# A change to a kernel

A Trainium2 kernel in raw Bass for eight cores. Each change is traced through the code before it is run; then its result is given, and at the end why.

## The inputs

From the reference program:

~~~python
D_MODEL = 1024
BATCH = 1
SEQ = 2048
DEPTH = 1
N_MIXERS = 3
D_FF = 4 * D_MODEL
RMS_EPS = 1e-6
NEG_INF = -1e30
NUM_BUCKETS = 32
REL_MAX_DISTANCE = 2048
DA_HEAD_DIM = 64
DA_HEADS = D_MODEL // (2 * DA_HEAD_DIM)
DA_Q_BLOCK = 128
LRU_WIDTH = D_MODEL
LRU_BLOCK_WIDTH = 256
LRU_BLOCKS = LRU_WIDTH // LRU_BLOCK_WIDTH
CONV_WIDTH = 4
LRU_C = 8.0
DIL_HEAD_DIM = 64
DIL_HEADS = D_MODEL // DIL_HEAD_DIM
DIL_PATTERNS = ((128, 1), (512, 4), (2048, 16))
DIL_GROUPS = len(DIL_PATTERNS)
BAND_BLOCK = 128
N_BIAS_COLS = 2 * DA_HEADS
kernel_name = 'hybrid_diffattn_rglru_dilated_adaln'
_drawn_inputs = setup_inputs
def setup_inputs(seed: int = 0) -> dict:
    key = jax.random.key(seed)
    ks = iter(jax.random.split(key, 40))
    n_a = len(range(0, DEPTH, N_MIXERS))
    n_b = len(range(1, DEPTH, N_MIXERS))
    n_c = len(range(2, DEPTH, N_MIXERS))
    D, W = D_MODEL, LRU_WIDTH
    def nrm(shape, scale):
        return jax.random.normal(next(ks), shape, jnp.float32) * scale
    def gain(shape):
        return 1.0 + nrm(shape, 0.05)
    inp = {}
    inp['x'] = nrm((BATCH, SEQ, D), 1.0)
    inp['c'] = nrm((BATCH, D), 1.0)
    inp['rel_bias'] = nrm((NUM_BUCKETS, N_BIAS_COLS), 0.5)
    inp['w_ada'] = nrm((DEPTH, D, 6 * D), 0.5 * D ** -0.5)
    inp['b_ada'] = nrm((DEPTH, 6 * D), 0.02)
    inp['norm_mix'] = gain((DEPTH, D))
    inp['norm_mlp'] = gain((DEPTH, D))
    inp['mlp_w1'] = nrm((DEPTH, D, D_FF), D ** -0.5)
    inp['mlp_w2'] = nrm((DEPTH, D_FF, D), D_FF ** -0.5)
    inp['da_w_qkv'] = nrm((n_a, D, 3 * D), D ** -0.5)
    inp['da_w_o'] = nrm((n_a, D, D), D ** -0.5)
    inp['da_q_gain'] = gain((n_a, DA_HEAD_DIM))
    inp['da_k_gain'] = gain((n_a, DA_HEAD_DIM))
    inp['da_lam_q1'] = nrm((n_a, DA_HEAD_DIM), 0.1)
    inp['da_lam_k1'] = nrm((n_a, DA_HEAD_DIM), 0.1)
    inp['da_lam_q2'] = nrm((n_a, DA_HEAD_DIM), 0.1)
    inp['da_lam_k2'] = nrm((n_a, DA_HEAD_DIM), 0.1)
    inp['da_sub_gain'] = gain((n_a, 2 * DA_HEAD_DIM))
    inp['lru_w_in'] = nrm((n_b, D, 2 * W), D ** -0.5)
    inp['lru_conv_w'] = nrm((n_b, CONV_WIDTH, W), CONV_WIDTH ** -0.5)
    inp['lru_conv_b'] = nrm((n_b, W), 0.02)
    inp['lru_w_x'] = nrm((n_b, LRU_BLOCKS, LRU_BLOCK_WIDTH, LRU_BLOCK_WIDTH), LRU_BLOCK_WIDTH ** -0.5)
    inp['lru_b_x'] = nrm((n_b, W), 0.02)
    inp['lru_w_a'] = nrm((n_b, LRU_BLOCKS, LRU_BLOCK_WIDTH, LRU_BLOCK_WIDTH), LRU_BLOCK_WIDTH ** -0.5)
    inp['lru_b_a'] = nrm((n_b, W), 0.02)
    a_c = jax.random.uniform(next(ks), (n_b, W), jnp.float32, minval=0.9, maxval=0.999)
    a0 = a_c ** (1.0 / LRU_C)
    inp['lru_a_param'] = jnp.log(a0) - jnp.log1p(-a0)
    inp['lru_w_out'] = nrm((n_b, W, D), W ** -0.5)
    inp['dil_w_qkv'] = nrm((n_c, D, DIL_GROUPS * 3 * D), D ** -0.5)
    inp['dil_w_o'] = nrm((n_c, D, D), D ** -0.5)
    inp['dil_q_gain'] = gain((n_c, DIL_HEAD_DIM))
    inp['dil_k_gain'] = gain((n_c, DIL_HEAD_DIM))
    return inp
def setup_inputs(seed=0):
    import zlib
    import numpy as np
    out = dict(_drawn_inputs(seed))
    spreads = {}
    factors = {'norm_mix': 8.0,
     'da_q_gain': 8.0,
     'da_k_gain': 8.0,
     'da_lam_q1': 8.0,
     'da_lam_k1': 28.46,
     'da_lam_q2': 8.0,
     'da_lam_k2': 8.0,
     'da_sub_gain': 4.732,
     'norm_mlp': 3.26}
    for name, (base, spread) in spreads.items():
        noise = np.random.default_rng([zlib.crc32(name.encode()), seed]).standard_normal(out[name].shape)
        drawn = base * np.exp(spread * noise) if base else spread * noise
        out[name] = __import__('jax').numpy.asarray(drawn.astype(out[name].dtype))
    for name, factor in factors.items():
        out[name] = (out[name] * factor).astype(out[name].dtype)
    return out
~~~

## The kernel

This version passes the check below. Parts that the changes do not touch are left out, as marked.

~~~python
import itertools
import math
from contextlib import ExitStack
import concourse.bass as bass
import numpy as np
from concourse import mybir
F32 = mybir.dt.float32
F32R = mybir.dt.float32r
ALU = mybir.AluOpType
ACT = mybir.ActivationFunctionType
CORES = 8
P = 128
# ... lines 13 to 18 left out
BANK = 512
# ... lines 20 to 156 left out
def keep_busy(nc, keep, ps, n):
    for _ in range(n):
        nc.tensor.matmul(ps, keep.ones[:], keep.ident[:], start=True, stop=True)
def project(nc, ins, keep, scr, shared):
# ... lines 161 to 206 left out
    with ExitStack() as ctx:
# ... lines 208 to 245 left out
        ps_t = [pb(f"ps_q{i}", [P, BANK]) for i in range(2)]
# ... lines 247 to 343 left out
        with nc.Block() as block:
# ... lines 345 to 450 left out
            def _(act):
# ... lines 452 to 467 left out
                def bias_row(n):
                    w = min(BANK, DIAG - n * BANK)
                    act.wait_ge(row_mm, n + 1)
                    nc.scalar.copy(row[:, n * BANK:n * BANK + w], ps_t[n % 2][0:2 * HEADS, 0:w]).then_inc(row_ok, 1)
# ... lines 472 to 493 left out
                def x_deviations(n):
                    act.wait_ge(root_mm, n + 1)
                    at = slice(n * GN, n * GN + GN) if n < GROUPS else slice(TOKENS, TOKENS + TILES)
                    nc.scalar.activation(root[:, at], ps_t[0][:, at], ACT.Sqrt, bias=keep.eps[:], scale=1.0 / D
# ... lines 498 to 511 left out
                def gained(u):
# ... lines 513 to 515 left out
                    nc.scalar.activation(done[:, u.n % 2], ps_t[u.of_kind % 2][:], ACT.Copy, scale=gain[:]
# ... lines 517 to 569 left out
                for u in units[TOKENS - 1:]:
# ... lines 571 to 592 left out
                    if u.n == LAST_V + 5:
                        act.wait_ge(lam_mm, 1)
                        nc.scalar.activation(lam[:, 2:4], ps_b[:, 0:2], ACT.Exp).then_inc(exp_a, 1)
                        nc.scalar.copy(kn[0:6 * DB, 0:P], ps_t[0][0:6 * DB, 0:P]).then_inc(exp_a, 1)
# ... lines 597 to 829 left out
            def _(pe):
                def bias_row(n):
# ... lines 832 to 835 left out
                    for part, r in enumerate((rel_hi, rel_lo)):
                        mm = nc.tensor.matmul(ps_t[n % 2][0:2 * HEADS, 0:w], r[:], hot_r[:, n % 2, 0:w],
# ... lines 838 to 862 left out
                def square_sums(g):
# ... lines 864 to 866 left out
                    for k in range(GN):
                        at = g * GN + k
                        mm = nc.tensor.matmul(ps_t[0][:, at:at + 1], summed(g)[:, k * P:(k + 1) * P], keep.one[:],
                                              start=True, stop=True)
                    mm.then_inc(root_mm, 1)
                def own_square_sums():
                    pe.wait_ge(own_ok, GROUPS)
                    pe.wait_ge(xsd_ok, GROUPS)
                    for t in range(TILES):
                        at = TOKENS + t
                        mm = nc.tensor.matmul(ps_t[0][:, at:at + 1], own_sum[:, t], keep.one[:], start=True, stop=True)
                    mm.then_inc(root_mm, 1)
                def gates_and_lambda():
                    pe.wait_ge(mod_d, 6)
                    pe.wait_ge(qk_ok, units[LAST_V - 1].of_kind + 1)
                    nc.tensor.transpose(ps_t[0][0:6 * DB, 0:P], keep.mod[:], keep.ident[:])
# ... lines 883 to 930 left out
                def transposes(u):
# ... lines 932 to 937 left out
                    for k in range(BANK // P):
                        at = slice(k * P, (k + 1) * P)
                        mm = nc.tensor.transpose(ps_t[u.of_kind % 2][:, at], kn[:, at], square)
# ... lines 941 to 951 left out
                keep_busy(nc, keep, ps_t[0][:, 0:P], 8)
# ... lines 953 to 989 left out
def attend(nc, ins, keep, scr, shared, ahead, o_all, dens):
    KB = S // P
    KC = S // BANK
    QB = BANK // P
    CH = [(1, c) for c in range(KC)] + [(0, c) for c in range(HALF // BANK)]
    WEIGHTS = [(t, c) for c in range(HALF // BANK) for t in (1, 0)] + [(1, c) for c in range(HALF // BANK, KC)]
    LAST = {c: n for n, (t, c) in enumerate(WEIGHTS)}
    N = len(CH)
    T1 = KC
    STEPS = HEADS * N
    AHEAD = 2
    BEHIND = N + 1
# ... lines 1002 to 1008 left out
    assert SUMS_AT > BEHIND + ROOT_HEADS * N - 1 + VAR_AT
    WO_HI_AT = [STEPS - 5, STEPS - 4]
    WO_LO_AT = [STEPS - 4, STEPS - 3]
    def stored_values(eng):
        for i in range(2):
            eng.wait_ge(shared.done_out[i], 16 * (len(projection_units()) // 2))
    def head_at(n, after):
        h = (n - after) // N - 1
        return [h] if (n - after) % N == 0 and 0 <= h < HEADS else []
# ... lines 1018 to 1023 left out
    with ExitStack() as ctx:
# ... lines 1025 to 1032 left out
        low = sb("low", [P, 2, 2, N])
# ... lines 1034 to 1037 left out
        ps_t = [pb(f"ps_t{i}", [P, BANK]) for i in range(2)]
# ... lines 1039 to 1065 left out
        with nc.Block() as block:
            @block.sync
            def _(sp):
                def load_qk(h):
                    if h >= 2:
                        sp.wait_ge(s_mm, N * (h - 1))
                    shared.load_q(sp, scr, h)
                    shared.load_k(sp, scr, h)
                def load_bias(h):
                    if h >= 2:
                        sp.wait_ge(add_ok, 2 * N * (h - 1))
                    shared.load_bias(sp, scr, h)
                def load_wo(half):
                    sp.wait_ge(add_ok, 2 * N * (HEADS - 1 + half))
                    for h in range(HALF_HEADS):
                        sp.dma_start(shared.wo_raw[half][:, h], wo_v[half * HALF_HEADS + h]
                                     ).then_inc(shared.wo_in[half * HALF_HEADS + h], 16)
                def load_v(h):
                    for half in range(2):
                        if h >= 2:
                            sp.wait_ge(pv_mm, KC * (h - 2) + KC // 2 * (half + 1))
                        shared.load_v(sp, scr, h, half)
                stored_values(sp)
                load_v(1)
                load_qk(2)
                for h in range(1, HEADS):
                    if h + 1 < HEADS:
                        load_bias(h + 1)
                    if h == HEADS - 1:
                        load_wo(0)
                    if h > 1:
                        load_v(h)
                    if h + 2 < HEADS:
                        load_qk(h + 2)
                load_wo(1)
                sp.wait_ge(shared.gates_out, 2 * 16)
                for n, gate in enumerate((shared.gate1, ahead.gate2)):
                    sp.dma_start(gate[:], scr.gates[n:n + 1].to_broadcast([P, D])).then_inc(shared.gates_in, 16)
            @block.tensor
            def _(pe):
                def scores(n):
                    h, i = divmod(n, N)
                    tile, c = CH[i]
                    if i == 0:
                        pe.wait_ge(q_in[h % 2], 16 * (h // 2 + 1))
                        pe.wait_ge(k_in[h % 2], 16 * (h // 2 + 1))
                    if n >= 2:
                        pe.wait_ge(add_ok, 2 * (n - 1))
                    cols = slice(tile * P, (tile + 1) * P)
                    keys = slice(c * BANK, (c + 1) * BANK)
                    for m in range(2):
                        at = slice(m * HD, (m + 1) * HD)
                        mm = nc.tensor.matmul(ps_s[n % 2][:, m], q[at, h % 2, cols], shared.k[h % 2][at, keys],
                                              start=True, stop=True)
                    mm.then_inc(s_mm, 1)
                def transposes(n):
                    h, i = divmod(n, N)
                    pe.wait_ge(comb_ok, n + 1)
                    if n >= 2:
                        pe.wait_ge(p_ok, n - 1)
                    tile, c = WEIGHTS[i]
                    start = place(tile, c).start
                    for k in range(QB):
                        at = start + k * P
                        rows = seen(tile, c * QB + k)
                        mm = nc.tensor.transpose(ps_t[n % 2][:, k * P:k * P + rows],
                                                 sc[0:rows, h % 2, 0, at:at + P], keep.ident[0:rows, 0:rows])
                    mm.then_inc(t_mm, 1)
                def values(n):
                    h, i = divmod(n, N)
                    c = WEIGHTS[i][1]
                    if LAST[c] != i:
                        return
                    pe.wait_ge(p_ok, n + 1)
                    pe.wait_ge(v_in[h % 2][c // (KC // 2)], 16 * (h // 2 + 1))
                    if h >= 2 and c == 0:
                        pe.wait_ge(var_out, h - 1)
                    for kb in range(c * QB, (c + 1) * QB):
                        cols = slice(0, OWN - kb * (P // CORES))
                        mm = nc.tensor.matmul(ps_o[h % 2][:, cols], shared.values_of(h)[:, kb], p[:, kb, cols], start=(kb == 0),
                                              stop=(kb == KB - 1))
                    mm.then_inc(pv_mm, 1)
                def mean_square(h):
                    pe.wait_ge(osq_ok, h + 1)
                    for t in range(TILES):
                        mm = nc.tensor.matmul(ps_o[h % 2][:, t:t + 1], o_sq[:, t * P:(t + 1) * P], keep.mean_e[:], start=True,
                                              stop=True)
                    mm.then_inc(var_mm, 1)
                def spread_roots():
# ... lines 1155 to 1162 stand in the diff
                    n = s - BEHIND
                    if 0 <= n < STEPS:
# ... lines 1165 to 1170 stand in the diff
                        mean_square(h)
                    if s == SPREAD_AT:
                        spread_roots()
                        keep_busy(nc, keep, ps_s[1][:, 0, 0:P], 8)
            @block.scalar
            def _(act):
                def exponential(h, tile, m):
                    i1 = T1 if tile else N
                    act.wait_ge(add_ok, 2 * (h * N + i1))
                    s = sc[:, h % 2, m, 0:S] if tile else sc[:, h % 2, m, S:S + HALF]
                    total = den1[:, h % 2, tile:tile + 1] if m else dens[:, tile, h:h + 1]
                    nc.scalar.activation(s, s, ACT.Exp, bias=low[:, h % 2, m, i1 - 1:i1], scale=-1.0,
                                         accum_out=total).then_inc(exp_ok, 1)
                def weights(n):
                    h, i = divmod(n, N)
                    tile, c = WEIGHTS[i]
                    act.wait_ge(t_mm, n + 1)
                    if h:
                        act.wait_ge(pv_mm, KC * (h - 1) + c + 1)
                    rows, at = seen(tile, c * QB), (TILES - 1 - tile) * P
                    nc.scalar.copy(p[:, c * QB:(c + 1) * QB, at:at + rows],
                                   ps_t[n % 2][:].rearrange("p (k q) -> p k q", q=P)[:, :, 0:rows]).then_inc(p_ok, 1)
                def output(h):
                    act.wait_ge(pv_mm, KC * (h + 1))
                    for t in range(TILES):
                        at = (TILES - 1 - t) * P
                        a = nc.scalar.copy(o_all[:, h, t * P:(t + 1) * P], ps_o[h % 2][:, at:at + P])
                    a.then_inc(o_ok, 1)
                def square(h):
                    act.wait_ge(o_ok, h + 1)
                    if h:
                        act.wait_ge(var_mm, h)
                    nc.scalar.activation(o_sq[:], o_all[:, h], ACT.Square).then_inc(osq_ok, 1)
                def variance(h):
                    act.wait_ge(var_mm, h + 1)
                    nc.scalar.copy(shared.var[:, h], ps_o[h % 2][:, 0:TILES]).then_inc(var_out, 1)
                def output_weights_hi(h):
                    act.wait_ge(shared.wo_in[h], 16)
                    act.wait_ge(s_mm, N * (HEADS - 1))
                    nc.scalar.copy(shared.wo_part(0, h), shared.wo_raw[0][:, h]).then_inc(wohi_ok, 1)
                def roots():
                    act.wait_ge(var_ok, 1)
                    nc.scalar.activation(shared.var[:, rooted], shared.var[:, rooted], ACT.Sqrt).then_inc(osd_ok, 1)
                def normed_hi():
                    act.wait_ge(on_ok, 1)
                    nc.scalar.copy(head_cols(shared.o_hi, 0), head_cols(o_all, 0)).then_inc(ohi_ok, 1)
                for s in range(END):
                    h, i = divmod(s, N)
                    if i == 0 and 0 < h <= HEADS:
                        exponential(h - 1, 0, 1)
                        exponential(h - 1, 0, 0)
                    if i >= T1 and h < HEADS:
                        exponential(h, 1, T1 + 1 - i)
                    n = s - BEHIND
                    if 0 <= n < STEPS:
                        weights(n)
                    for h in head_at(n, OUT_AT):
                        output(h)
                    for h in head_at(n, SQUARE_AT):
                        square(h)
                    for h in head_at(n, VAR_AT):
                        variance(h)
                    if s in WO_HI_AT:
                        output_weights_hi(WO_HI_AT.index(s))
                    if s == ROOTS_AT:
                        roots()
                    if s == NORM_LO_AT:
                        normed_hi()
            @block.gpsimd
            def _(pool):
                def output_weights_lo(h):
                    pool.wait_ge(wohi_ok, h + 1)
                    nc.gpsimd.tensor_tensor(shared.wo_part(1, h), shared.wo_raw[0][:, h], f32(shared.wo_part(0, h)),
                                            ALU.subtract).then_inc(wolo_ok, 1)
                for h in range(len(WO_LO_AT)):
                    output_weights_lo(h)
            @block.vector
            def _(dve):
                def add_bias(n, m):
                    h, i = divmod(n, N)
                    tile, c = CH[i]
                    if m == 1:
                        dve.wait_ge(s_mm, n + 1)
                        if i == 0:
                            dve.wait_ge(b_in[h % 2], 16 * (h // 2 + 1))
                        if h >= 2:
                            dve.wait_ge(t_mm, N * (h - 2) + WEIGHTS.index((tile, c)) + 1)
                    first = i in (0, T1)
                    if not first:
                        dve.wait_ge(add_ok, 2 * n - 1 + (1 - m))
                    x0 = (HALF if tile == 0 else 0) + c * BANK
                    nc.vector.tensor_tensor_reduce(sc[:, h % 2, m, place(tile, c)], ps_s[n % 2][:, m],
                                                   shared.bias[h % 2][:, m, x0:x0 + BANK], 1.0,
                                                   FAR if first else low[:, h % 2, m, i - 1:i], ALU.add, ALU.min,
                                                   low[:, h % 2, m, i:i + 1]).then_inc(add_ok, 1)
                def weigh(n):
                    h, i = divmod(n, N)
                    tile = WEIGHTS[i][0]
                    dve.wait_ge(exp_ok, 2 * (TILES * h + i) + 2)
                    nc.vector.reciprocal(coef[:, i, 0:1], den1[:, h % 2, tile:tile + 1]).then_inc(rec_ok, 1)
                def weigh_on(n):
                    h, i = divmod(n, N)
                    tile = WEIGHTS[i][0]
                    dve.wait_ge(rec_ok, TILES * h + i + 1)
                    nc.vector.scalar_tensor_tensor(out=coef[:, i, 1:2], in0=dens[:, tile, h:h + 1],
                                                   scalar=keep.neg_lambda[:], in1=coef[:, i, 0:1], op0=ALU.mult,
                                                   op1=ALU.mult).then_inc(coef_ok, 1)
                def combine(n):
                    h, i = divmod(n, N)
                    tile, c = WEIGHTS[i]
                    if i < TILES:
                        dve.wait_ge(coef_ok, TILES * h + i + 1)
                    a, b = sc[:, h % 2, 0, place(tile, c)], sc[:, h % 2, 1, place(tile, c)]
                    nc.vector.scalar_tensor_tensor(out=a, in0=b, scalar=coef[:, 1 - tile, 1:2], in1=a, op0=ALU.mult,
                                                   op1=ALU.add).then_inc(comb_ok, 1)
                def mean_squares():
                    den = dens[:].rearrange("p t h -> p h t")
                    nc.vector.scalar_tensor_tensor(out=shared.den_sq[:], in0=den, scalar=EPS, in1=den, op0=ALU.mult,
                                                   op1=ALU.mult).then_inc(den_ok, 1)
                    dve.wait_ge(den_ok, 1)
                    dve.wait_ge(var_out, ROOT_HEADS)
                    nc.vector.tensor_tensor(shared.var[:, rooted], shared.var[:, rooted], shared.den_sq[:, rooted], ALU.add
                                            ).then_inc(var_ok, 1)
                def root_reciprocals():
                    dve.wait_ge(osd_ok, 1)
                    nc.vector.reciprocal(shared.var[:, rooted], shared.var[:, rooted]).then_inc(ors_ok, 1)
                    dve.wait_ge(ors_ok, 1)
                    dve.wait_ge(t_mm, N * (HEADS - 1))
                def normed():
                    dve.wait_ge(rs_mm, 1)
                    o = head_cols(o_all, 0)
                    nc.vector.scalar_tensor_tensor(out=o, in0=o, scalar=keep.sub_gain[:], in1=ps_n, op0=ALU.mult,
                                                   op1=ALU.mult).then_inc(on_ok, 1)
                def normed_lo():
# ... lines 1305 to 1314 stand in the diff
                        weigh(n)
                    if s < STEPS:
                        add_bias(s, 0)
                    if first:
                        weigh_on(n)
                    if 0 <= n < STEPS:
                        combine(n)
                    if s == SUMS_AT:
                        mean_squares()
                    if s == DIAGONALS_AT:
                        root_reciprocals()
                        roots_as_diagonals(nc, keep, shared, 0).then_inc(odg_ok, 1)
                    if s == NORM_AT:
                        normed()
                    if s == NORM_LO_AT:
                        normed_lo()
def head_cols(a, g):
    return a[:, g * GH:(g + 1) * GH].rearrange("p h q -> p (h q)")
def roots_as_diagonals(nc, keep, shared, g):
    ident = keep.ident[:].rearrange("p (b n) -> p b n", b=1)
    roots = shared.var[:, g * GH:(g + 1) * GH].rearrange("p h t -> p (h t)").rearrange("p (b n) -> p b n", n=1)
    return nc.vector.tensor_tensor(shared.o_dg[:, g % 2].rearrange("p (b n) -> p b n", n=P),
                                   ident.to_broadcast([P, GH * TILES, P]), roots.to_broadcast([P, GH * TILES, P]), ALU.mult)
class Ahead:
    RAWS = 2
    def place(self, nc, ctx, ins):
        def sb(name, shape, dt=F32):
            return ctx.enter_context(nc.sbuf_tensor(name, shape, dt))
        def sem(name):
            return ctx.enter_context(nc.semaphore(name))
        self.w2_raw = sb("w2_raw", [P, self.RAWS, FB, D])
        self.h_hi = sb("h2_hi", [P, DB, OWN], F32R)
        self.h_lo = sb("h2_lo", [P, DB, OWN], F32R)
        self.w1_in = [sem(f"w1_in{i}") for i in range(self.RAWS)]
        self.w2_in = [sem(f"w2_in{i}") for i in range(self.RAWS)]
        self.w1hi_ok = sem("w1hi_ok")
        self.w1lo_ok = sem("w1lo_ok")
        self.w2hi_ok = sem("w2hi_ok")
        self.w2lo_ok = sem("w2lo_ok")
        self.w1_v = ins["mlp_w1"][0].rearrange("(b p) f -> p b f", p=P)
        self.w2_v = ins["mlp_w2"][0].rearrange("(b p) n -> p b n", p=P)
    def load_w1(self, sp, i):
        sp.dma_start(self.w1_raw[:, i % self.RAWS], self.w1_v[:, :, i * FC:(i + 1) * FC]).then_inc(
            self.w1_in[i % self.RAWS], 16)
    def load_w2(self, sp, i):
        sp.dma_start(self.w2_raw[:, i % self.RAWS], self.w2_v[:, i * FB:(i + 1) * FB]).then_inc(
            self.w2_in[i % self.RAWS], 16)
def mix(nc, keep, o_all, dens, shared, ins, ahead):
    GROUPS = HEADS // GH
    LAST = 5
    HB = DB // 2
    halves = [slice(n * BANK, (n + 1) * BANK) for n in range(D // BANK)]
    with ExitStack() as ctx:
        def sb(name, shape, dt=F32):
            return ctx.enter_context(nc.sbuf_tensor(name, shape, dt))
        def pb(name, shape):
            return ctx.enter_context(nc.psum_tensor(name, shape, F32))
        def sem(name):
            return ctx.enter_context(nc.semaphore(name))
        shared.wo_lo.append(sb("wo_lo1", [P, HALF_HEADS, D], F32R))
        hf = shared.hf
        xn, gy = shared.xn, shared.gy
        o_hi, o_lo = shared.o_hi, shared.o_lo
        gate1 = shared.gate1
        var = shared.var[:, HEADS - GH:]
        st = sb("st", [P, TILES, 2])
        ps_y = [pb(f"ps_y{t}", [P, D]) for t in range(TILES)]
        ps_n = [pb(f"ps_n{i}", [P, BANK]) for i in range(2)]
        ps_g = [pb(f"ps_g{i}", [P, BANK]) for i in range(2)]
        x_in = sem("xo_in")
        wohi_ok = sem("wohi1_ok")
        wolo_pool = sem("wolo_pool")
        wolo_dve = sem("wolo_dve")
        var_ok = sem("last_var_ok")
        osd_ok = sem("last_osd_ok")
        ors_ok = sem("last_ors_ok")
        odg_ok = sem("last_odg_ok")
        rs_mm = sem("last_rs_mm")
        on_ok = sem("last_on_ok")
        ohi_ok = sem("last_ohi_ok")
# ... lines 1395 to 1410 left out
        with nc.Block() as block:
# ... lines 1412 to 1549 left out
            def _(pe):
# ... lines 1551 to 1592 left out
                keep_busy(nc, keep, ps_n[0][:, 0:P], 10)
                transposes(1)
                keep_busy(nc, keep, ps_n[0][:, 0:P], 10)
# ... lines 1596 to 1736 left out
        keep = Persist(nc, ctx)
# ... lines 1738 to 1779 left out
~~~

## The check

Each version is built for the chip and then run in the instruction-level simulator with its race detector on. The run must end, and the outputs must be finite and agree with the reference within bounds. A version can fail by a data race, a semaphore race, a deadlock, NaN or inf, wrong values, a read of memory that it has not written, or a refusal by the build. The simulator fills memory that was never written with NaN and refuses most reads of bytes that still belong to an earlier tile. The race detector takes semaphore waits and drains, with what follows from them, as order. Queue order serves between TensorE's matmuls and transposes, except in the row-tile case below; on another engine it does not order a compute instruction's write after an earlier compute instruction's read, whatever the distance. It also counts as data races, when nothing orders them, two engines on one PSUM bank and 32-partition quadrant, reads included; two matmuls from different row tiles of one tiling mode into one bank and quadrant; and two Pool instructions in which different Q7 cores both read or both write the same 16 partitions, the cores being counted from each operand's start partition. A wait on an engine's compute instruction covers its earlier compute instructions. Most reads of SBUF or PSUM bytes last written under another tensor's name are refused, padding included.

## Change 1, to the kernel above

~~~diff
--- before.py
+++ after.py
@@ -1155,8 +1155,6 @@
                     pe.wait_ge(odg_ok, 1)
                     pe.wait_ge(add_ok, 2 * STEPS)
                     nc.tensor.matmul(ps_n, keep.ones[:], shared.o_dg[:, 0], start=True, stop=True).then_inc(rs_mm, 1)
-                for n in range(2 * QB):
-                    keep_busy(nc, keep, ps_t[n % 2][:, n // 2 * P:(n // 2 + 1) * P], 1)
                 for n in range(AHEAD):
                     scores(n)
                 for s in range(END):
@@ -1165,6 +1163,9 @@
                         transposes(n)
                     if s + AHEAD < STEPS:
                         scores(s + AHEAD)
+                    if s < QB:
+                        for i in range(2):
+                            keep_busy(nc, keep, ps_t[i][:, s * P:(s + 1) * P], 1)
                     if LAG <= n < STEPS + LAG:
                         values(n - LAG)
                     for h in head_at(n, MEAN_AT):
@@ -1305,10 +1306,11 @@
                     dve.wait_ge(ohi_ok, 1)
                     nc.vector.tensor_tensor(head_cols(shared.o_lo, 0), head_cols(o_all, 0), f32(head_cols(shared.o_hi, 0)),
                                             ALU.subtract).then_inc(olo_ok, 1)
-                stored_values(dve)
                 for s in range(END):
                     n = s - BEHIND
                     first = 0 <= n < STEPS and n % N < TILES
+                    if s == N:
+                        stored_values(dve)
                     if s < STEPS:
                         add_bias(s, 1)
                     if first:
~~~

### Trace

1. Hunks in order.
 - PE: the loop that fills `ps_t[0]` and `ps_t[1]` before the first `scores` is removed.
 - PE: for `s < QB`, two `keep_busy` matmuls per step follow `scores(s + AHEAD)`, on columns `s*P:(s+1)*P` of both `ps_t` banks.
 - DVE: `stored_values(dve)` leaves the queue's head and stands before `add_bias(s, 1)` at `s == N`. It waits on `shared.done_out[0]` and `[1]`.

2. Constants: S is 2048 and BANK 512, so KC=4, KB=16, QB=4. With HEADS=8 and 256 own rows per core, HALF is 1024. CH has 4+2 entries, so N=6, STEPS=48, T1=4, BEHIND=7.

3. Does the new fill cover the same bytes? The old loop ran n=0..7: bank n%2, block n//2. The new one runs s=0..3 with i=0,1: blocks 0:128, 128:256, 256:384 and 384:512 of both banks. The eight regions are identical.

4. Who needs them? `weights` copies `ps_t[n % 2]` as [P, 4, rows], with rows set by the chunk's first block, while `transposes` writes fewer columns for later blocks and only some partitions. The surplus must therefore hold finite data under this name. The first transpose is n=0 at s=7; the last fill is at s=3, earlier on the same queue. Bank 1 is first transposed at s=8. `weights(0)` waits `t_mm >= 1`, which covers the earlier fills. No ScalarE read can overlap one.

5. Can a fill overwrite a transpose? At s=3, n=-4, so none exists. At s=4 the condition is false.

6. Do the fills conflict with neighbouring scores? `scores` writes `ps_s[n % 2][:, m]`, one 512-column bank per m, from row halves 0:64 and 64:128. The fills write `ps_t`, separate banks, with `start=True`, so clearing bits there touches no score. Operands are the unchanged `keep.ones` and `keep.ident`. Each fill fits one bank.

7. Does PE stall in a cycle? At s=0 it issues `scores(2)`, waiting `add_ok >= 2`; at s=3 `scores(5)` waits `add_ok >= 8`, from DVE steps 0..3, which need `s_mm` 1..4 from scores 0..3, already issued. The fills have no wait. At s=4 `scores(6)` waits `add_ok >= 10`, given by DVE step 4, before the moved wait.

8. Can the moved DVE wait block for ever? DVE reaches s=6 and waits for projection stores. Those DMAs were issued in the projection, and SP waits for the same totals at its head. They depend on nothing in `attend`. The awaited value is the final count per semaphore, so no different increment can meet it.

9. What did the early wait protect? DVE touches no DRAM, so what the wait can guard is SBUF that the stores still read, the projection's `done`, against any tensor of `attend` that may be placed over it. In steps 0..5 DVE now writes, unguarded, `sc[:, 0, m, ...]` and `low[:, 0, ...]`. At s=6, h=1 starts and `sc[:, 1]` is first written, right after the wait.

10. Which other engines inherited that guard through `add_ok`? ScalarE at s=4 and 5 runs `exponential(0, 1, 1)` and `(0, 1, 0)`, waiting `add_ok >= 8`; at s=6 the tile 0 pair waits `add_ok >= 12`. They write `sc[:, 0]`, `den1[:, 0]` and `dens`, now without the guard. `p` is first written by `weights(0)`, which needs `t_mm`, hence `comb_ok >= 1` from DVE s=7, after the wait. `coef` is also written at s=7. `o_sq`, `o_all` and the output weights come later. SP's loads have their own wait.

11. So does `done` lie under `sc[:, 0]`, `low` or `den1`? `sc` takes 2*2*3072*4 = 49152 bytes per partition, half of it head parity 1; `done` is two 512-column buffers, 4 KiB. The allocations of `done` and `sc` are in left-out lines, so their addresses cannot be formed. A pass needs `done` under `sc[:, 1]`, `p`, or another tensor guarded from s=6 on. The chosen step is exactly the first use of the other half.

12. Do head 0's inputs depend on the removed order? Scores wait `q_in` and `k_in`, the bias waits `b_in`, values wait `v_in`. Each has its own semaphore, so the DVE wait carried none of them.

13. Weighing: the fills close on queue order and `t_mm`; no cycle or semaphore ambiguity appears. The riskiest access is the write of `sc[:, 0]` and `low` in steps 0..5 beside the last `done` stores; a data race follows only if those bytes overlap, and no printed line shows that. For `sc[:, 1]` the line `if s == N: stored_values(dve)` closes it. The forecast is a pass, with a data race as the remaining risk.

Verdict before the run: it passes the check (chance of passing: 68 in 100).

### Result

The version passed the check. It also gave the right result on a Trainium2 chip.

## Why change 1 passed

A near version read memory that it had not written, or went out of bounds:

~~~text
RuntimeError: Attempt to read data for psum tensor ps_t1 (id: 12) accessed memory that's potentially conflicting with
  - ps_q1 (line 211, 
~~~

From that version to this one:

~~~diff
--- before.py
+++ after.py
@@ -1164,4 +1164,7 @@
                     if s + AHEAD < STEPS:
                         scores(s + AHEAD)
+                    if s < QB:
+                        for i in range(2):
+                            keep_busy(nc, keep, ps_t[i][:, s * P:(s + 1) * P], 1)
                     if LAG <= n < STEPS + LAG:
                         values(n - LAG)
~~~

Removing the early fill could most easily have broken the read in `weights`. It copies all four 128-column blocks to the depth `rows` of the chunk's first block, while `transposes` writes only `k * P:k * P + rows` with each block's own `rows`. `seen` is left out. If it follows `OWN - kb * (P // CORES)`, the n=1 transposes (tile 0, chunk 0) write 128, 112, 96 and 80 columns, and the copy reads 128 of each.

The near version, which lacks the new fills, was refused: "Attempt to read data for psum tensor ps_t1", bytes conflicting with `ps_q1`. The reader is likely `weights(1)`, the first copy from `ps_t[1]`.

The line that keeps it right is `keep_busy(nc, keep, ps_t[i][:, s * P:(s + 1) * P], 1)` under `if s < QB`. It writes all 512 columns of both banks in steps 0 to 3. The first transpose comes at s=7, and `act.wait_ge(t_mm, n + 1)` also covers the earlier TensorE writes. The rule, from the check, is that most reads of bytes last written under another name are refused, and this copy is one of them.

The near diff leaves the vector hunk alone, so its run isolates the fills. The pass shows no race reported for the vector wait moved to `s == N`; what lay under the first buffers rests on left-out allocations.

The trace in hindsight. The forecast was right. Steps 3 and 4 decided it: equal coverage, then finished before the first transpose and copy. Step 4 has one false phrase, that `transposes` writes "only some partitions": the output is `ps_t[n % 2][:, k * P:k * P + rows]`, all 128 partitions, and only the columns are fewer. Steps 9 to 11 left open whether the `done` stores lie under `sc[:, 0]`, `low` or `den1`; the pass settles that the detector reports no such race, though not the addresses. Step 11 rested on left-out allocations for both sizes, and its "A pass needs" is too strong: the version also passes if nothing written in steps 0 to 5, or by ScalarE's tile 0 pair at s=6, lies over `done`, guarded or not, or if other waits, such as those behind the loads on `q_in` and `k_in`, already order the stores concerned. Step 13 ranked that doubt above the fill, whose absence is what the near run shows failing.

To carry over. When a PSUM fill is moved or removed, compare the columns that the later copy reads with those that the partial transposes write, and check that every surplus column is written under the present tensor's name before the first copy.
